# Column indexing of the weight operand in the spare matmuls at the tail of the layer kernel

A Trainium2 kernel in Tile, reviewed for correctness before it was run.

## The reference

~~~python
import math
import jax, jax.numpy as jnp
from jax import lax
import numpy as np
D_MODEL = 2048
BATCH = 1
SEQ = 256
DEPTH = 1
HEAD_DIM = 128
N_HEADS_A = 8
N_HEADS_B = 8
MIX_WIDTH = (N_HEADS_A + N_HEADS_B) * HEAD_DIM
KV_RANK = 256
IDX_HEADS = 16
IDX_DIM = 64
TOPK_MAX = 256
N_BUCKETS = 32
MAX_DISTANCE = 128
D_FF = 5632
CONV_WIDTH = 3
Q_BLOCK = 128
EPS = 1e-6
COL_SIZES = (
    N_HEADS_A * HEAD_DIM,
    KV_RANK,
    IDX_HEADS * IDX_DIM,
    IDX_DIM,
    IDX_HEADS,
    N_HEADS_B * HEAD_DIM,
    N_HEADS_B * HEAD_DIM,
    N_HEADS_B * HEAD_DIM,
    N_HEADS_B,
)
D_IN = sum(COL_SIZES)
kernel_name = 'hymba_dsa_fox_convffn_layer'
def rmsnorm(x, g):
    xf = x.astype(jnp.float32)
    y = xf * lax.rsqrt(jnp.mean(xf * xf, axis=-1, keepdims=True) + EPS)
    return (y * g.astype(jnp.float32)).astype(x.dtype)
def t5_bucket(n):
    max_exact = N_BUCKETS // 2
    nf = jnp.maximum(n, 1).astype(jnp.float32)
    large = max_exact + (jnp.log(nf / max_exact) / math.log(MAX_DISTANCE / max_exact)
                         * (N_BUCKETS - max_exact)).astype(jnp.int32)
    large = jnp.minimum(large, N_BUCKETS - 1)
    return jnp.where(n < max_exact, n, large)
def to_blocks(a):
    b, l = a.shape[0], a.shape[1]
    a = a.reshape((b, l // Q_BLOCK, Q_BLOCK) + a.shape[2:])
    return jnp.moveaxis(a, 1, 0)
def from_blocks(a):
    a = jnp.moveaxis(a, 0, 1)
    return a.reshape((a.shape[0], a.shape[1] * a.shape[2]) + a.shape[3:])
def dsa_mixer(q, c_kv, q_idx, k_idx, w_idx, w_uk, w_uv, t5_table):
    L = q.shape[1]
    nb = L // Q_BLOCK
    topk = min(TOPK_MAX, L // 4)
    key_pos = jnp.arange(L)
    q_lat = jnp.einsum('bthd,hdr->bthr', q, w_uk)
    def block(args):
        blk, ql, qi, wi = args
        t_pos = blk * Q_BLOCK + jnp.arange(Q_BLOCK)
        causal = key_pos[None, :] <= t_pos[:, None]
        dots = jnp.einsum('bthd,bsd->bths', qi, k_idx).astype(jnp.float32) * (IDX_DIM ** -0.5)
        score = jnp.einsum('bth,bths->bts', wi.astype(jnp.float32) * (IDX_HEADS ** -0.5),
                           jax.nn.relu(dots))
        score = jnp.where(causal[None], score, -jnp.inf)
        _, sel = lax.top_k(score, topk)
        c_sel = jax.vmap(lambda c, i: c[i])(c_kv, sel)
        dist = t_pos[None, :, None] - sel
        valid = dist >= 0
        bias = t5_table[t5_bucket(jnp.maximum(dist, 0))]
        logits = (jnp.einsum('bthr,btkr->bthk', ql, c_sel).astype(jnp.float32) * (HEAD_DIM ** -0.5)
                  + jnp.moveaxis(bias, -1, 2).astype(jnp.float32))
        logits = jnp.where(valid[:, :, None, :], logits, -jnp.inf)
        p = jax.nn.softmax(logits, axis=-1).astype(c_sel.dtype)
        return jnp.einsum('bthk,btkr->bthr', p, c_sel)
    o_lat = from_blocks(lax.map(block, (jnp.arange(nb), to_blocks(q_lat),
                                        to_blocks(q_idx), to_blocks(w_idx))))
    return jnp.einsum('bthr,hrd->bthd', o_lat, w_uv)
def fox_mixer(q, k, v, log_f):
    L = q.shape[1]
    nb = L // Q_BLOCK
    key_pos = jnp.arange(L)
    cum = jnp.cumsum(log_f.astype(jnp.float32), axis=1)
    cum_k = jnp.moveaxis(cum, 1, 2)
    def block(args):
        blk, qb, cq = args
        t_pos = blk * Q_BLOCK + jnp.arange(Q_BLOCK)
        causal = key_pos[None, :] <= t_pos[:, None]
        decay = jnp.moveaxis(cq, 1, 2)[..., None] - cum_k[:, :, None, :]
        logits = jnp.einsum('bthd,bshd->bhts', qb, k).astype(jnp.float32) * (HEAD_DIM ** -0.5) + decay
        logits = jnp.where(causal[None, None], logits, -jnp.inf)
        p = jax.nn.softmax(logits, axis=-1).astype(v.dtype)
        return jnp.einsum('bhts,bshd->bthd', p, v)
    return from_blocks(lax.map(block, (jnp.arange(nb), to_blocks(q), to_blocks(cum))))
def conv_ffn(h, w_up, conv_w, conv_b, w_down):
    L = h.shape[1]
    u = h @ w_up
    up = jnp.pad(u, ((0, 0), (CONV_WIDTH - 1, 0), (0, 0)))
    acc = conv_b
    for j in range(CONV_WIDTH):
        acc = acc + conv_w[j] * up[:, j:j + L]
    gate, val = jnp.split(acc, 2, axis=-1)
    return (jax.nn.silu(gate) * val) @ w_down
def setup_inputs(seed: int = 0) -> dict:
    key = jax.random.key(seed)
    ks = jax.random.split(key, 15)
    f32 = jnp.float32
    n = lambda k, s: jax.random.normal(k, s, f32)
    return {
        'x': n(ks[0], (BATCH, SEQ, D_MODEL)),
        'w_in': n(ks[1], (DEPTH, D_MODEL, D_IN)) * D_MODEL ** -0.5,
        'kv_norm_g': 1.0 + 0.02 * n(ks[2], (DEPTH, KV_RANK)),
        'w_uk': n(ks[3], (DEPTH, N_HEADS_A, HEAD_DIM, KV_RANK)) * KV_RANK ** -0.5,
        'w_uv': n(ks[4], (DEPTH, N_HEADS_A, KV_RANK, HEAD_DIM)) * KV_RANK ** -0.5,
        't5_table': 0.5 * n(ks[5], (N_BUCKETS, N_HEADS_A)),
        'fgate_b': 3.0 + 0.1 * n(ks[6], (DEPTH, N_HEADS_B)),
        'w_o': n(ks[7], (DEPTH, MIX_WIDTH, D_MODEL)) * MIX_WIDTH ** -0.5,
        'norm1_g': 1.0 + 0.02 * n(ks[8], (DEPTH, D_MODEL)),
        'norm2_g': 1.0 + 0.02 * n(ks[9], (DEPTH, D_MODEL)),
        'w_up': n(ks[10], (DEPTH, D_MODEL, 2 * D_FF)) * D_MODEL ** -0.5,
        'conv_w': 0.5 * n(ks[11], (DEPTH, CONV_WIDTH, 2 * D_FF)),
        'conv_b': 0.02 * n(ks[12], (DEPTH, 2 * D_FF)),
        'w_down': n(ks[13], (DEPTH, D_FF, D_MODEL)) * D_FF ** -0.5,
        'final_g': 1.0 + 0.02 * n(ks[14], (D_MODEL,)),
    }
def reference(x, w_in, kv_norm_g, w_uk, w_uv, t5_table, fgate_b, w_o, norm1_g, norm2_g,
              w_up, conv_w, conv_b, w_down, final_g):
    B, L, _ = x.shape
    split_points = [int(s) for s in np.cumsum(COL_SIZES)[:-1]]
    for l in range(DEPTH):
        h = rmsnorm(x, norm1_g[l])
        proj = h @ w_in[l]
        aq, akv, aiq, aik, aiw, bq, bk, bv, bf = jnp.split(proj, split_points, axis=-1)
        c_kv = rmsnorm(akv, kv_norm_g[l])
        o_a = dsa_mixer(aq.reshape(B, L, N_HEADS_A, HEAD_DIM), c_kv,
                        aiq.reshape(B, L, IDX_HEADS, IDX_DIM), aik, aiw,
                        w_uk[l], w_uv[l], t5_table)
        log_f = jax.nn.log_sigmoid(bf.astype(jnp.float32) + fgate_b[l].astype(jnp.float32))
        o_b = fox_mixer(bq.reshape(B, L, N_HEADS_B, HEAD_DIM),
                        bk.reshape(B, L, N_HEADS_B, HEAD_DIM),
                        bv.reshape(B, L, N_HEADS_B, HEAD_DIM), log_f)
        mix = jnp.concatenate([o_a.reshape(B, L, -1), o_b.reshape(B, L, -1)], axis=-1)
        x = x + mix @ w_o[l]
        x = x + conv_ffn(rmsnorm(x, norm2_g[l]), w_up[l], conv_w[l], conv_b[l], w_down[l])
    return rmsnorm(x, final_g)
_drawn_inputs = setup_inputs
def setup_inputs(seed=0):
    import zlib
    import numpy as np
    out = dict(_drawn_inputs(seed))
    spreads = {}
    factors = {'kv_norm_g': 8.0, 'fgate_b': 35.696, 'norm2_g': 4.828, 'conv_b': 4.455, 'final_g': 7.749}
    for name, (base, spread) in spreads.items():
        noise = np.random.default_rng([zlib.crc32(name.encode()), seed]).standard_normal(out[name].shape)
        drawn = base * np.exp(spread * noise) if base else spread * noise
        out[name] = __import__('jax').numpy.asarray(drawn.astype(out[name].dtype))
    for name, factor in factors.items():
        out[name] = (out[name] * factor).astype(out[name].dtype)
    return out
~~~

## The kernel before

This version read memory that it had not written, or went out of bounds:

~~~text
RuntimeError: Attempt to read data for sbuf tensor wh_11158 (id: 1626) accessed memory that's potentially conflicting with
  - wh_11047 (line 113, id: 1613)
~~~

~~~python
import math
from contextlib import ExitStack
import numpy as np
import concourse.bass as bass
import concourse.tile as tile
from concourse import mybir
from concourse._compat import with_exitstack
from concourse.masks import make_identity
F32 = mybir.dt.float32
F32R = mybir.dt.float32r
AF = mybir.ActivationFunctionType
ALU = mybir.AluOpType
T = 256
DM = 2048
KT = DM // 128
FF = 5632
FT = FF // 128
EPS = 1e-6
BIG = 1e30
HEADS = 8
NB, MAXD = 32, 128
G1, G2, GF, KVG, FB, CW, CB = 0, 16, 32, 48, 50, 51, 51 + 264
NVEC = CB + 88
NG = CW
SQ, TK, KV, SLE = 3000, 2600, 1500, 0
WARM = 9
SL = 1400
RAW, WB, LOOK = 3, 4, 2
MANUAL = ("PE", "Activation", "DVE", "Pool")
@with_exitstack
def layer(ctx: ExitStack, tc: tile.TileContext, xT: bass.AP, vec: bass.AP, onehot: bass.AP,
          table: bass.AP, win: bass.AP, wkv: bass.AP, wo: bass.AP, wup: bass.AP, wdn: bass.AP,
          out: bass.AP):
    nc = tc.nc
    pe, act, dve, pool = nc.tensor, nc.scalar, nc.vector, nc.gpsimd
    PSUM = bass.MemoryType.PSUM
    const = ctx.enter_context(tc.tile_pool(name="const", bufs=1))
    wpool = ctx.enter_context(tc.tile_pool(name="weights", bufs=1))
    tmp = ctx.enter_context(tc.tile_pool(name="tmp", bufs=2))
    psa = ctx.enter_context(tc.tile_pool(name="psa", bufs=3, space=PSUM))
    psb = ctx.enter_context(tc.tile_pool(name="psb", bufs=5, space=PSUM))
    dram = ctx.enter_context(tc.tile_pool(name="dram", bufs=1, space=bass.MemoryType.DRAM))
    ctx.enter_context(tc.manual_schedule(engines={getattr(mybir.EngineType, e) for e in MANUAL}))
    def f32(ap):
        return ap.bitcast(F32)
    clock = [0.0]
    queue = []
    def step(job):
        try:
            job[0] += next(job[1])
        except StopIteration:
            queue.remove(job)
    def due():
        return min(queue, key=lambda j: j[0])
    def tick(ns):
        clock[0] += ns
        while queue and due()[0] <= clock[0]:
            step(due())
    def advance():
        clock[0] = max(clock[0], due()[0])
        step(due())
    def later(gen, lag=0):
        job = [clock[0] + lag, gen]
        queue.append(job)
        return job
    def finish(*jobs):
        while any(j in queue for j in jobs):
            advance()
    def wait(*jobs):
        while any(j in queue for j in jobs):
            yield 200
    vt = const.tile([128, NVEC], F32, name="vt")
    x_sb = const.tile([128, KT, T], F32, name="x_sb")
    xg = const.tile([128, KT, 2, T], F32R, name="xg")
    ident = const.tile([128, 128], F32, name="ident")
    ones = const.tile([128, 2], F32, name="ones")
    mhalf = const.tile([128, 2], F32, name="mhalf")
    dve.memset(ones, 1.0)
    act.activation(mhalf, ones, AF.Copy, scale=-0.5)
    def split(h, l, src, scale=None, n=T):
        if scale is None:
            act.activation(h, src, AF.Copy)
            yield 250 + n * 0.85
            dve.tensor_sub(l, src, f32(h))
        else:
            act.activation(h, src, AF.Copy, scale=scale)
            yield 250 + n * 0.85
            dve.scalar_tensor_tensor(l, src, scale, f32(h), op0=ALU.mult, op1=ALU.subtract)
        yield 200 + n * 1.1
    class Stream:
        def __init__(self):
            self.loads, self.pieces, self.loaded, self.taken = [], [], 0, 0
            self.ready = {}
        def add(self, src, n, before=None, cuts=None):
            for o in range(0, n, 1024):
                self.pieces.append((len(self.loads), o, min(1024, n - o), before))
            self.loads.append((src, n, cuts))
        def load(self, upto):
            while self.loaded <= min(upto, len(self.loads) - 1):
                src, n, cuts = self.loads[self.loaded]
                raw = wpool.tile([128, 2048], F32, name="raw", bufs=RAW)
                self.loads[self.loaded] = raw
                cuts = cuts or [(0, n, None)]
                for o, e, other in cuts:
                    if other:
                        other()
                    nc.sync.dma_start(raw[:, o:e], src[:, o:e])
                self.loaded += 1
        def prepare(self, i):
            e, o, n, before = self.pieces[i]
            if o == 0:
                self.load(e + RAW - 1)
            wh = wpool.tile([128, 1024], F32R, name="wh", bufs=WB)
            wl = wpool.tile([128, 1024], F32R, name="wl", bufs=WB)
            raw = self.loads[e]
            xs = before(o // 1024) if before else []
            m = 512 if i < 2 else n
            for c in range(0, n, m):
                for k in xs[c // 512:(c + m) // 512]:
                    act.activation(xg[:, k, 0], x_sb[:, k], AF.Copy, scale=vt[:, G1 + k:G1 + k + 1])
                act.activation(wh[:, c:c + m], raw[:, o + c:o + c + m], AF.Copy)
            yield 300 + n * 0.85
            for c in range(0, n, m):
                for k in xs[c // 512:(c + m) // 512]:
                    dve.scalar_tensor_tensor(xg[:, k, 1], x_sb[:, k], vt[:, G1 + k:G1 + k + 1], f32(xg)[:, k, 0],
                                             op0=ALU.mult, op1=ALU.subtract)
                dve.tensor_sub(wl[:, c:c + m], raw[:, o + c:o + c + m], f32(wh)[:, c:c + m])
            self.ready[i] = (wh, wl)
        def take(self):
            i = self.taken
            self.taken += 1
            for n in range(LOOK + 1) if i == 0 else [LOOK]:
                if i + n < len(self.pieces):
                    later(self.prepare(i + n), 0 if i else 1200 * n)
            while i not in self.ready:
                advance()
            return self.ready.pop(i)
    ws = Stream()
    def mac(acc, wh, wl, r, first, last):
        pe.matmul(acc, wh, r, start=first, stop=False, skip_group_check=True)
        pe.matmul(acc[:, 0], wl, r[:, 0], start=False, stop=last, skip_group_check=True)
    def evict(acc, out=None):
        t = tmp.tile([128, T], F32, name="ev_t")
        act.activation(t, acc[:, 1], AF.Copy)
        yield 550
        u = tmp.tile([128, T], F32, name="ev_u", bufs=3) if out is None else out
        dve.tensor_add(u, acc[:, 0], t)
        yield 500
        return u
    def proj(n, rhs):
        acc = psa.tile([128, 2, T], F32, name="acc")
        for k in range(n):
            if k % 8 == 0:
                wh, wl = ws.take()
            c = slice(k % 8 * 128, k % 8 * 128 + 128)
            mac(acc, wh[:, c], wl[:, c], rhs(k), k == 0, k == n - 1)
            tick(325)
        return acc
    def xrhs(k):
        return xg[:, k]
    def square_sums(parts, sqsum, first, last):
        for tt in range(2):
            pe.matmul(parts[tt], sqsum[:, tt * 128:tt * 128 + 128], ones[:, 0:1], start=first, stop=last,
                      skip_group_check=True)
    def sum_banks():
        return [psb.tile([128, 512], F32, name="att")[:, 0:1] for _ in range(2)]
    def token_scale(sqsums, width):
        yield SL
        parts = sum_banks()
        for n, q in enumerate(sqsums):
            square_sums(parts, q, n == 0, n == len(sqsums) - 1)
        yield 700
        r = yield from inverse_root(parts, width)
        return r
    def inverse_root(parts, width):
        v = tmp.tile([128, 2], F32, name="ts_v")
        for tt in range(2):
            dve.tensor_scalar(v[:, tt:tt + 1], parts[tt], 1.0 / width, EPS, op0=ALU.mult, op1=ALU.add)
        yield 200
        r = tmp.tile([128, 2], F32, name="ts_r")
        e = tmp.tile([128, 2], F32, name="ts_e")
        pool.tensor_tensor(r, v, mhalf, op=ALU.pow)
        yield 850
        r2 = tmp.tile([128, 2], F32, name="ts_r2")
        dve.tensor_mul(e, r, r)
        dve.scalar_tensor_tensor(e, v, -0.5, e, op0=ALU.mult, op1=ALU.mult)
        dve.scalar_tensor_tensor(r2, e, 1.5, r, op0=ALU.add, op1=ALU.mult)
        yield 800
        return r2
    def along_free(r):
        yield SL
        ps = psb.tile([128, 512], F32, name="att")
        for tt in range(2):
            pe.matmul(ps[:, tt * 128:tt * 128 + 128], r[:, tt:tt + 1].to_broadcast([128, 128]), ident,
                      start=True, stop=True)
        yield 900
        return ps[:, :T]
    with ExitStack() as mctx:
        mixp = mctx.enter_context(tc.tile_pool(name="mixp", bufs=1))
        mix = mixp.tile([128, 16, 2, T], F32R, name="mix")
        with ExitStack() as actx:
            ap1 = actx.enter_context(tc.tile_pool(name="ap1", bufs=1))
            ap2 = actx.enter_context(tc.tile_pool(name="ap2", bufs=2))
            sq = ap1.tile([128, T], F32, name="sqsum", tag="tm")
            rs1 = ap1.tile([128, 2], F32, name="rs1")
            rb = ap1.tile([128, T], F32, name="rb")
            rbq = ap1.tile([128, T], F32, name="rbq")
            def squares(c):
                s4 = ap1.tile([128, 4, T], F32, name="s4", tag="e0")
                act.activation(s4, x_sb[:, 4 * c:4 * c + 4], AF.Square)
                yield 1200
                p4 = sq if c == 0 else tmp.tile([128, T], F32, name="p4", bufs=1)
                dve.tensor_reduce(p4, s4.rearrange("p k t -> p t k"), axis=mybir.AxisListType.X, op=ALU.add)
                yield 1300
                if c:
                    pool.tensor_add(sq, sq, p4)
                    yield 900
            def norm1():
                yield from wait(*sqjobs)
                r = yield from token_scale([sq], DM)
                dve.tensor_copy(rs1, r)
                ps = yield from along_free(r)
                act.activation(rb, ps, AF.Copy)
                act.activation(rbq, ps, AF.Copy, scale=128.0 ** -0.5)
                yield 900
            sqjobs = []
            def split_x(c):
                def before(n):
                    if n == 1:
                        sqjobs.append(later(squares(c), SQ))
                    return [4 * c + 2 * n, 4 * c + 2 * n + 1]
                return before
            def load_x(a, b):
                def go():
                    if a == 0:
                        nc.sync.dma_start(vt[:, :NG], vec[:, :NG])
                    nc.sync.dma_start(x_sb[:, a:b], xT[:, a:b])
                return go
            ws.add(win[0], 2048, split_x(0), [(0, 512, load_x(0, 1)), (512, 1024, load_x(1, 2)), (1024, 1536, load_x(2, 4)),
                                         (1536, 2048, None)])
            for c in range(1, 4):
                ws.add(win[c], 2048, split_x(c), [(0, 1024, load_x(4 * c, 4 * c + 2)),
                                                     (1024, 2048, load_x(4 * c + 2, 4 * c + 4))])
            for n in range(4, 35):
                if n == 33:
                    ws.add(wkv[0], 1024)
                ws.add(win[n], 2048)
            for pr in range(4):
                ws.add(win[35 + 2 * pr], 2048)
                if pr < 3:
                    ws.add(wkv[pr + 1], 1024)
                ws.add(win[36 + 2 * pr], 2048)
            for n in range(16):
                ws.add(wo[n], 2048)
            for n in range(88):
                ws.add(wup[n], 2048)
            for n in range(16):
                for c in (0, 2048, 4096):
                    m = min(2048, FF - c)
                    ws.add(wdn[n][:, c:c + m], m)
            ws.load(1)
            nc.sync.dma_start(vt[:, NG:], vec[:, NG:])
            make_identity(nc, ident)
            accs = [psa.tile([128, 2, T], F32, name="acc") for _ in range(3)]
            accs.append(psb.tile([128, 2, T], F32, name="att"))
            s = ap1.tile([128, T], F32, name="s")
            kx = ap1.tile([128, 2, 2, T], F32R, name="kx")
            sm = ap1.tile([128, T], F32, name="sm")
            tm = ap1.tile([128, 2, 128], F32, name="tm", tag="tm")
            tn = ap1.tile([128, 2, 8], F32, name="tn")
            nhl = ap1.tile([128, 2, T], F32R, name="nhl")
            dve.memset(f32(nhl), 0.0)
            identr = ap1.tile([128, 192], F32R, name="identr")
            pool.memset(f32(identr), 0.0)
            act.activation(identr[:, 64:192], ident, AF.Copy)
            warm = psb.tile([128, 512], F32, name="att")
            for _ in range(WARM):
                pe.matmul(warm, nhl[:, 0, :128], nhl.rearrange("p a t -> p (a t)"), start=True, stop=True)
            pool.memset(f32(kx), 0.0)
            pool.memset(sm, 0.0)
            def per_token():
                yield SL
                ps = psb.tile([128, 512], F32, name="att")
                for tt in range(2):
                    pe.transpose(ps[:, tt * 128:tt * 128 + 128], sm[:, tt * 128:tt * 128 + 128], ident)
                yield 700
                return ps[:, :256].rearrange("p (a c) -> p a c", a=2)
            def index_keys(acc):
                yield from evict(acc, s)
                yield from wait(n1)
                dve.tensor_mul(s, s, rb)
                yield 500
                dve.scalar_tensor_tensor(sm[64:80], s[64:80], 1.0 / 32.0, rb[64:80], op0=ALU.mult, op1=ALU.mult)
                yield from split(kx[0:64, 0, 0], kx[0:64, 1, 0], s[0:64])
                ps = yield from per_token()
                act.activation(tm, ps, AF.Copy)
                ps = psb.tile([128, 512], F32, name="att")
                pe.matmul(ps, identr[:, 0:128], kx[:, :, 0], start=True, stop=True)
                yield 700
                act.activation(kx[64:128, :, 1], ps[64:128].rearrange("p (a t) -> p a t", a=2), AF.Copy)
                yield 700
            def gates():
                yield from wait(mj)
                G = slice(96, 104)
                gw = ap1.tile([128, 5, T], F32, name="gw", tag="e0")
                z, ab, y, y2, pl = (gw[G, n] for n in range(5))
                e = ab
                P1, P2 = 1000, 900
                pool.tensor_scalar(z, s[G], vt[G, FB:FB + 1], None, op0=ALU.add)
                yield P1
                pool.tensor_scalar(y, z, -1.0, None, op0=ALU.mult)
                yield P1
                dve.tensor_tensor(ab, z, y, op=ALU.min)
                yield P2
                act.activation(e, ab, AF.Exp)
                yield 600
                pool.tensor_scalar(y2, e, 2.0, None, op0=ALU.add)
                yield P1
                dve.reciprocal(y, y2)
                yield 2500
                pool.tensor_mul(y, y, e)
                yield P2
                pool.tensor_mul(y2, y, y)
                yield P2
                pool.tensor_scalar(pl, y2, 2.0 / 17, 2.0 / 15, op0=ALU.mult, op1=ALU.add)
                yield P1
                for n in (13, 11, 9, 7, 5, 3, 1):
                    pool.tensor_mul(pl, pl, y2)
                    yield P2
                    pool.tensor_scalar(pl, pl, 2.0 / n, None, op0=ALU.add)
                    yield P1
                pool.tensor_mul(pl, pl, y)
                yield P2
                pool.tensor_scalar(z, z, -1.0, 0.0, op0=ALU.mult, op1=ALU.max)
                yield P1
                pool.tensor_add(pl, pl, z)
                pool.memset(ab, 1.0)
                yield P1
                dve.tensor_tensor_scan(sm[G], ab, pl, 0.0, ALU.mult, ALU.add)
                yield 900
                yield from split(nhl[:, 0], nhl[:, 1], sm)
                ps = yield from per_token()
                act.activation(tn, ps[:, :, 96:104], AF.Copy)
                yield 600
            av = ap1.tile([128, 4, T], F32, name="av", tag="e1")
            csq = [av[:, 2 + rt] for rt in range(2)]
            cT = ap1.tile([128, 2, 2, T], F32R, name="cT")
            def latent_half(rt, acc):
                yield from evict(acc, av[:, rt])
                yield from wait(n1)
                dve.tensor_mul(av[:, rt], av[:, rt], rb)
                yield 500
                act.activation(csq[rt], av[:, rt], AF.Square)
                yield 550
            def latent():
                yield from wait(*lj)
                r = yield from token_scale(csq, 256)
                rc = yield from along_free(r)
                for rt in range(2):
                    dve.scalar_tensor_tensor(av[:, rt], av[:, rt], vt[:, KVG + rt:KVG + rt + 1], rc,
                                             op0=ALU.mult, op1=ALU.mult)
                    yield 500
                for rt in range(2):
                    yield from split(cT[:, rt, 0], cT[:, rt, 1], av[:, rt])
            tdd = dram.tile([128, HEADS * 384], F32, name="tdd")
            td1 = dram.tile([HEADS, 384], F32, name="td1")
            def t5():
                oh = ap2.tile([NB, 384], F32, name="oh", tag="p")
                nc.sync.dma_start(oh, onehot)
                tb = ap2.tile([NB, HEADS], F32, name="tb", tag="st")
                nc.sync.dma_start(tb, table)
                yield 10000
                ps = psb.tile([128, 512], F32, name="att")
                pe.matmul(ps[:HEADS, :384], tb, oh, start=True, stop=True)
                yield 1000
                td = ap2.tile([HEADS, 384], F32, name="td", tag="p")
                act.activation(td, ps[:HEADS, :384], AF.Copy)
                yield 1000
                nc.sync.dma_start(td1, td)
                nc.sync.dma_start(tdd, bass.AP(tensor=td1.tensor, offset=td1.offset,
                                               ap=[[0, 128], [1, HEADS * 384]]))
            sc = ap1.tile([128, 384], F32, name="sc")
            def causal(t, fill):
                v = t[:, 128:384].rearrange("p (b j) -> p b j", b=2)
                pool.affine_select(v, v, pattern=[[0, 2], [-1, 128]], compare_op=ALU.is_ge, fill=fill,
                                   base=0, channel_multiplier=1)
            def query(acc, scale, box):
                u = None if scale is None else ap2.tile([128, T], F32, name="qf", bufs=3)
                u = yield from evict(acc, u)
                if scale is not None:
                    pool.tensor_mul(u, u, scale)
                    yield 850
                q = ap2.tile([128, 2, T], F32R, name="qk", bufs=4)
                yield from split(q[:, 0], q[:, 1], u)
                box += [q, u]
            def index_scores(i, acc):
                box = []
                yield from query(acc, None, box)
                qi = box[0]
                yield from wait(mj)
                if i:
                    yield from wait(ij[i - 1])
                yield SL
                for tt in (1, 0):
                    nk = 128 + 128 * tt
                    d = psb.tile([128, 512], F32, name="att")
                    dv = d[:, :2 * nk].rearrange("p (a k) -> p a k", a=2)
                    ts = slice(tt * 128, tt * 128 + 128)
                    pe.matmul(dv, qi[:, 0, ts], kx[:, 0, :, :nk], start=True, stop=False)
                    pe.matmul(dv, qi[:, 0, ts], kx[:, 1, :, :nk], start=False, stop=False)
                    pe.matmul(dv, qi[:, 1, ts], kx[:, 0, :, :nk], start=False, stop=True)
                    yield 300 + 2.7 * nk
                    rl = ap2.tile([128, 512], F32, name="rl", tag="kk", bufs=4)
                    act.activation(rl[:, :2 * nk], d[:, :2 * nk], AF.Relu)
                    yield 350 + 1.7 * nk
                    o = sc[:, 0:256] if tt else sc[:, 256:384]
                    for a in range(2):
                        w = tm[:, tt, 64 + 2 * i + a:65 + 2 * i + a]
                        r = rl[:, a * nk:a * nk + nk]
                        if i == 0 and a == 0:
                            dve.tensor_scalar(o, r, w, None, op0=ALU.mult)
                        else:
                            dve.scalar_tensor_tensor(o, r, w, o, op0=ALU.mult, op1=ALU.add)
            wk = ap1.tile([128, 384], F32, name="wk")
            m8 = ap1.tile([128, 16], F32, name="m8")
            mb = wk
            def topk():
                yield from wait(*ij)
                yield 800
                causal(sc, -3e38)
                yield 1000
                for r in range(8):
                    for tt in (1, 0):
                        c = slice(0, 256) if tt else slice(256, 384)
                        src = wk if r else sc
                        dve.max(m8[:, tt * 8:tt * 8 + 8], src[:, c])
                        dve.match_replace(wk[:, c], m8[:, tt * 8:tt * 8 + 8], src[:, c], -3e38)
                        yield TK
                dve.tensor_tensor(mb, wk, sc, op=ALU.is_equal)
                dve.tensor_scalar(mb, mb, -BIG, None, op0=ALU.mult)
            def head(q, k, comb, v, col, slot, slack):
                (q, qf), (k, kf), (v, vf) = q, k, v
                yield slack
                lg = psb.tile([128, 512], F32, name="att")
                pe.matmul(lg[:, 0:128], qf[:, 0:128], kf[:, 0:128], start=True, stop=True)
                o = lg[:, T:2 * T]
                pe.matmul(o, q[:, 0, 128:], k[:, 0], start=True, stop=False)
                pe.matmul(o, q[:, 0, 128:], k[:, 1], start=False, stop=False)
                pe.matmul(o, q[:, 1, 128:], k[:, 0], start=False, stop=True)
                yield 900
                p = ap2.tile([128, 384], F32, name="p")
                st = ap2.tile([128, 8], F32, name="st")
                parts = ((0, 256, 256, 0), (1, 0, 128, 256))
                for i, o, n, w in parts:
                    dve.tensor_tensor_reduce(out=p[:, w:w + n], in0=lg[:, o:o + n], in1=comb[:, w:w + n],
                                             op0=ALU.add, op1=ALU.min, scale=-1.0, scalar=3e38,
                                             accum_out=st[:, i:i + 1])
                yield 500
                for i, o, n, w in parts:
                    act.activation(p[:, w:w + n], p[:, w:w + n], AF.Exp, bias=st[:, i:i + 1], scale=-1.0,
                                   accum_out=st[:, 2 + i:3 + i])
                yield 1150
                dve.reciprocal(st[:, 4:6], st[:, 2:4])
                dve.tensor_scalar(p[:, 0:256], p[:, 0:256], st[:, 4:5], None, op0=ALU.mult)
                dve.tensor_scalar(p[:, 256:384], p[:, 256:384], st[:, 5:6], None, op0=ALU.mult)
                yield 900 + slack
                tp = psb.tile([128, 512], F32, name="att")
                for dst, s_ in ((0, 256), (128, 0), (256, 128)):
                    pe.transpose(tp[:, dst:dst + 128], p[:, s_:s_ + 128], ident)
                yield 950
                pt = ap1.tile([128, 2, 256], F32R, name="pt", tag=f"e{slot % 2}")
                ptf = ap2.tile([128, 128], F32, name="ptf")
                act.activation(pt[:, 0], tp[:, :256], AF.Copy)
                act.activation(ptf, tp[:, 256:384], AF.Copy)
                yield 500
                dve.tensor_sub(pt[:, 1], tp[:, :256], f32(pt)[:, 0])
                yield 500 + slack
                o = psb.tile([128, 512], F32, name="att")
                c = slice(col, col + 128)
                for n, (a, b) in enumerate(((0, 0), (0, 1), (1, 0))):
                    pe.matmul(o[:, :T], v[:, a, c], pt[:, b], start=(n == 0), stop=False, skip_group_check=True)
                pe.matmul(o[:, 128:T], vf[:, c], ptf, start=False, stop=True, skip_group_check=True)
                yield 900
                yield from split(mix[:, slot, 0], mix[:, slot, 1], o[:, :T])
            def keys_values(wh, wl, box):
                wh, wl = (w.rearrange("p (a m c) -> p a m c", a=2, m=2) for w in (wh, wl))
                os_ = []
                for hh in range(2):
                    c = slice(hh * 128, hh * 128 + 128)
                    o = psb.tile([128, 512], F32, name="att")
                    n = 0
                    for rt in range(2):
                        for w, b in ((wh, 0), (wh, 1), (wl, 0)):
                            pe.matmul(o[:, :T], w[:, 0, rt, c], cT[:, rt, b], start=(n == 0), stop=(n == 5))
                            n += 1
                    yield 900
                    t = ap2.tile([128, 2, T], F32R, name="kk", tag="kk", bufs=4)
                    tf = ap2.tile([128, 128], F32, name="kf", bufs=4)
                    box.append((t, tf))
                    yield from split(t[:, 0], t[:, 1], o[:, :T])
                    act.activation(tf, o[:, :128], AF.Copy)
                o = psb.tile([128, 512], F32, name="att")
                for tt in range(2):
                    ts = slice(tt * 128, tt * 128 + 128)
                    n = 0
                    for rt in range(2):
                        for w, b in ((wh, 0), (wh, 1), (wl, 0)):
                            pe.matmul(o[:, tt * T:tt * T + T], cT[:, rt, b, ts], w[:, 1, rt, :],
                                      start=(n == 0), stop=(n == 5))
                            n += 1
                yield 1600
                v = ap2.tile([128, 2, 256], F32R, name="v")
                vf = ap2.tile([128, 256], F32, name="vf")
                box.append((v, vf))
                act.activation(vf, o[:, T:], AF.Copy)
                yield from split(v[:, 0], v[:, 1], o[:, :T])
            later(t5(), 6000)
            for c in range(4):
                if c < 3:
                    for n in range(2):
                        wh, wl = ws.take()
                        for j in range(2):
                            for f in range(4):
                                w = slice((4 * j + f) * 128, (4 * j + f) * 128 + 128)
                                k = 4 * c + 2 * n + j
                                mac(accs[f], wh[:, w], wl[:, w], xg[:, k], k == 0, False)
                                tick(325)
                else:
                    p = [ws.take(), ws.take()]
                    n1 = later(norm1())
                    for f, js in ((0, (0, 1)), (1, (0, 1)), (0, (2, 3)), (1, (2, 3)), (2, range(4)), (3, range(4))):
                        for j in js:
                            wh, wl = p[j // 2]
                            w = slice((j % 2 * 4 + f) * 128, (j % 2 * 4 + f) * 128 + 128)
                            mac(accs[f], wh[:, w], wl[:, w], xg[:, 12 + j], False, j == 3)
                            tick(325)
                        if 3 not in js:
                            continue
                        if f == 0:
                            mj = later(index_keys(accs[0]))
                            later(gates(), 1000)
                        elif f == 3:
                            ij = [later(index_scores(0, accs[3]))]
                        else:
                            lj = (lj if f == 2 else []) + [later(latent_half(f - 1, accs[f]))]
            lat = later(latent(), 1000)
            for i in range(1, 8):
                ij.append(later(index_scores(i, proj(KT, xrhs))))
            tk = later(topk())
            def values(accs, v):
                act.activation(v[1], accs[1][:, 0], AF.Copy, scale=rs1[:, 1:2])
                yield from split(v[0][:, 0], v[0][:, 1], accs[0][:, 0], rs1[:, 0:1])
            def decay(cb, h):
                nk = psb.tile([128, 512], F32, name="att")
                sel = identr[:, 160 + h:161 + h].to_broadcast([128, 128])
                pe.matmul(nk[:, :T], sel, nhl[:, 0], start=True, stop=False)
                pe.matmul(nk[:, :T], sel, nhl[:, 1], start=False, stop=True)
                yield 500
                for tt, w, n in ((1, 0, 256), (0, 256, 128)):
                    dve.tensor_scalar(cb[:, w:w + n], nk[:, :n], tn[:, tt, h:h + 1], None, op0=ALU.subtract)
                yield 800
                causal(cb, -BIG)
            def head_b(acc, qbox, qjob, cb, djob, v, vjob, col, slot):
                box = []
                yield from query(acc, rb, box)
                yield from wait(qjob, djob, vjob)
                yield from head(qbox, box, cb, v, col, slot, SL)
            for pr in range(4):
                accs = [psa.tile([128, 2, T], F32, name="acc") for _ in range(2)]
                for k in range(KT):
                    if k % 4 == 0:
                        wh, wl = ws.take()
                    c = slice(k % 4 * 256, k % 4 * 256 + 256)
                    for tt in range(2):
                        ts = slice(tt * 128, tt * 128 + 128)
                        a = accs[tt][:, 0]
                        pe.matmul(a, xg[:, k, 0, ts], wh[:, c], start=(k == 0), stop=False)
                        pe.matmul(a, xg[:, k, 0, ts], wl[:, c], start=False, stop=False)
                        pe.matmul(a, xg[:, k, 1, ts], wh[:, c], start=False, stop=(k == KT - 1))
                        tick(327)
                v = (ap2.tile([128, 2, 256], F32R, name="v"), ap2.tile([128, 256], F32, name="vf"))
                vjob = later(values(accs, v))
                for hh in range(2):
                    h = 2 * pr + hh
                    cb = ap2.tile([128, 384], F32, name="comb")
                    djob = later(decay(cb, h), 1000)
                    if h == 7:
                        finish(lat)
                        kv = []
                        kvjob = later(keys_values(*ws.take(), kv), KV)
                    acc = proj(KT, xrhs)
                    qbox = []
                    qjob = later(query(acc, rbq, qbox))
                    acc = proj(KT, xrhs)
                    later(head_b(acc, qbox, qjob, cb, djob, v, vjob, hh * 128, h))
            def bias(cb, h):
                for w, n, j in ((0, 256, 0), (256, 128, 128)):
                    nc.sync.dma_start(cb[:, w:w + n], bass.AP(
                        tensor=tdd.tensor, offset=tdd.offset + h * 384 + 127 + j, ap=[[HEADS * 384 - 1, 128], [1, n]]))
                yield 4000
                pool.tensor_add(cb, cb, mb)
            def head_a(acc, cb, bjob, kv, kvjob, hh, slot):
                box = []
                yield from query(acc, rbq, box)
                yield from wait(bjob, kvjob)
                yield from head(box, kv[hh], cb, kv[2], hh * 128, slot, SL if slot < 14 else SLE)
            finish(tk)
            jobs = []
            for pr in range(4):
                for hh in range(2):
                    h = 2 * pr + hh
                    cb = ap2.tile([128, 384], F32, name="comb")
                    bjob = later(bias(cb, h))
                    acc = proj(KT, xrhs)
                    jobs.append(later(head_a(acc, cb, bjob, kv, kvjob, hh, 8 + h)))
                    if hh == 0 and pr < 3:
                        kv2 = []
                        kvjob2 = later(keys_values(*ws.take(), kv2), 2500)
                kv, kvjob = kv2, kvjob2
            wo_accs = [psa.tile([128, 2, T], F32, name="acc") for _ in range(2)]
            last = []
            for o in range(2):
                for k in range(14):
                    if k % 8 == 0:
                        wh, wl = ws.take()
                    c = slice(k % 8 * 128, k % 8 * 128 + 128)
                    if k > 7:
                        finish(jobs[k - 8])
                    mac(wo_accs[o], wh[:, c], wl[:, c], mix[:, k], k == 0, False)
                    tick(325)
                last.append((wh, wl))
            for k in (14, 15):
                finish(jobs[k - 8])
                for o, (wh, wl) in enumerate(last):
                    c = slice((k - 8) * 128, (k - 7) * 128)
                    mac(wo_accs[o], wh[:, c], wl[:, c], mix[:, k], False, k == 15)
                    tick(325)
        ssq = const.tile([128, T], F32, name="ssq")
        def residual(o, acc, up):
            u = yield from evict(acc)
            x = x_sb[:, o]
            dve.tensor_add(x, x, u)
            yield 500
            if up:
                yield from split(xg[:, o, 0], xg[:, o, 1], x, vt[:, G2 + o:G2 + o + 1])
            q = tmp.tile([128, T], F32, name="p4", bufs=1)
            act.activation(ssq if o == 0 else q, x, AF.Square)
            yield 550
            if o:
                pool.tensor_add(ssq, ssq, q)
                yield 850
            if not up:
                dve.tensor_scalar(x, x, vt[:, GF + o:GF + o + 1], None, op0=ALU.mult)
        xj = [later(residual(o, wo_accs[o], True), 200 * o) for o in range(2)]
        for o in range(2, 16):
            xj.append(later(residual(o, proj(KT, lambda k: mix[:, k]), True)))
    with ExitStack() as fctx:
        fp = fctx.enter_context(tc.tile_pool(name="fp", bufs=1))
        fw = fctx.enter_context(tc.tile_pool(name="fw", bufs=2))
        rb2 = fp.tile([128, T], F32, name="rb2")
        def norm2():
            yield from wait(*xj)
            r = yield from token_scale([ssq], DM)
            ps = yield from along_free(r)
            act.activation(rb2, ps, AF.Copy)
            yield 550
        n2 = later(norm2())
        g = fp.tile([128, FT, 2, T], F32R, name="g")
        us = [fp.tile([128, T + 2], F32, name=f"us{n}") for n in range(2)]
        for u in us:
            pool.memset(u[:, 0:2], 0.0)
        def conv(f, acc, gate):
            s_ = yield from evict(acc)
            yield from wait(n2)
            u = us[f % 2]
            pool.tensor_mul(u[:, 2:], s_, rb2)
            yield 850
            c = fw.tile([128, T], F32, name=f"conv{f % 2}", tag=f"conv{f % 2}", bufs=2 - f % 2)
            act.activation(c, u[:, 2:], AF.Identity, scale=vt[:, CW + 3 * f + 2:CW + 3 * f + 3],
                           bias=vt[:, CB + f:CB + f + 1])
            yield 550
            for j in (1, 0):
                dve.scalar_tensor_tensor(c, u[:, j:j + T], vt[:, CW + 3 * f + j:CW + 3 * f + j + 1], c,
                                         op0=ALU.mult, op1=ALU.add)
            yield 900
            if gate is None:
                act.activation(c, c, AF.Silu)
                yield 550
                boxes[f].append(c)
            else:
                gj, gbox = gate
                yield from wait(gj)
                pool.tensor_mul(c, gbox[0], c)
                yield 850
                yield from split(g[:, f // 2, 0], g[:, f // 2, 1], c)
        boxes = {}
        gj = []
        def hrhs(k):
            finish(xj[k])
            return xg[:, k]
        for i in range(FT):
            boxes[2 * i] = []
            gate = later(conv(2 * i, proj(KT, hrhs), None))
            gj.append(later(conv(2 * i + 1, proj(KT, hrhs), (gate, boxes[2 * i]))))
        def grhs(k):
            finish(gj[k])
            return g[:, k]
        oj = []
        for o in range(15):
            oj.append(later(residual(o, proj(FT, grhs), False)))
        gb = fw.tile([128, 512], mybir.dt.bfloat16, name="gb", tag="conv0", bufs=2)
        act.activation(gb, f32(g)[:, 0:2].rearrange("p k a t -> p (k a t)")[:, 0:512], AF.Copy)
        zz = fw.tile([128, 256], F32R, name="zz", tag="conv1", bufs=1)
        dve.memset(f32(zz), 0.0)
        acc = psa.tile([128, 2, T], F32, name="acc")[:, 0]
        for k in range(FT):
            if k % 8 == 0:
                wh, wl = ws.take()
            w = slice(k % 8 * 128, k % 8 * 128 + 128)
            pe.matmul(acc, wh[:, w], g[:, k, 0], start=(k == 0), stop=False)
            pe.matmul(acc, wh[:, w], g[:, k, 1], start=False, stop=False)
            pe.matmul(acc, wl[:, w], g[:, k, 0], start=False, stop=(k == FT - 1))
            tick(327)
            if k == FT - 8:
                finish(*oj)
                parts = sum_banks()
                square_sums(parts, ssq, True, False)
        x = x_sb[:, 15]
        dve.tensor_add(x, acc, x)
        q = tmp.tile([128, T], F32, name="p4", bufs=1)
        dve.tensor_mul(q, x, x)
        square_sums(parts, q, False, True)
        box = []
        def norm3():
            r = yield from inverse_root(parts, DM)
            ps = yield from along_free(r)
            box.append(ps)
        n3 = later(norm3())
        dve.tensor_scalar(x, x, vt[:, GF + 15:GF + 16], None, op0=ALU.mult)
        finish(n3)
        rb3 = box[0]
        spare = psb.tile([128, 512], F32, name="att")
        for j in range(6):
            pe.matmul(spare, wh[:, j * 128:j * 128 + 128], g[:, j], start=True, stop=True)
        for j in range(6):
            pe.matmul(spare, gb[:, 0:128], gb, start=True, stop=True)
        for j in range(6):
            pe.matmul(spare[:, :256], wh[:, j * 128:j * 128 + 128], zz, start=True, stop=True)
        for j in range(6):
            pe.matmul(spare, wh[:, j * 128:j * 128 + 128], xg[:, j], start=True, stop=True)
        for a, b in ((0, 1), (1, 2), (2, 4), (4, 8), (8, 12), (12, 16)):
            dve.tensor_tensor(x_sb[:, a:b], rb3[:, None, :].to_broadcast([128, b - a, T]), x_sb[:, a:b], op=ALU.mult)
            nc.sync.dma_start(out[:, a:b], x_sb[:, a:b])
def _bucket(n):
    n = np.asarray(n)
    ex = NB // 2
    nf = np.maximum(n, 1).astype(np.float32)
    large = ex + (np.log(nf / np.float32(ex)) / np.float32(math.log(MAXD / ex))
                  * np.float32(NB - ex)).astype(np.int32)
    return np.where(n < ex, n, np.minimum(large, NB - 1))
def _layout(i):
    f = lambda n: np.asarray(i[n])
    asc = np.ascontiguousarray
    def tiles(w, n):
        k, c = w.shape
        return asc(w.reshape(k // 128, 128, c // n, n).transpose(2, 1, 0, 3).reshape(c // n, 128, k // 128 * n))
    def cols(v):
        return v.reshape(-1, 128).T
    w = f("w_in")[0]
    cut = np.cumsum([1024, 256, 1024, 64, 16, 1024, 1024, 1024])
    aq, akv, aiq, aik, aiw, bq, bk, bv, bf = np.split(w, cut, axis=1)
    misc = np.zeros((DM, 128), np.float32)
    misc[:, 0:64], misc[:, 64:80], misc[:, 96:104] = aik, aiw, bf
    bqt, bkt = tiles(bq, 128), tiles(bk, 128)
    bvt = tiles(bv, 256).reshape(4, 128, 2, 2048).transpose(0, 2, 1, 3)
    aiqt = tiles(aiq, 128)
    first = np.concatenate([tiles(misc, 128), tiles(akv, 128), aiqt[:1]])
    first = first.reshape(4, 128, 4, 4, 128).transpose(2, 1, 3, 0, 4).reshape(4, 128, 2048)
    parts = [first, aiqt[1:]]
    for p in range(4):
        parts += [bvt[p], bqt[2 * p:2 * p + 1], bkt[2 * p:2 * p + 1], bqt[2 * p + 1:2 * p + 2], bkt[2 * p + 1:2 * p + 2]]
    parts.append(tiles(aq, 128))
    win = asc(np.concatenate(parts))
    uk = f("w_uk")[0].reshape(4, 2, 128, 2, 128).transpose(0, 4, 3, 1, 2)
    uv = f("w_uv")[0].reshape(4, 2, 2, 128, 128).transpose(0, 3, 2, 1, 4)
    wkv = asc(np.stack([uk, uv], axis=2).reshape(4, 128, 1024))
    wo = f("w_o")[0]
    wo = tiles(np.concatenate([wo[1024:], wo[:1024]]), 128)
    def pairs(a):
        s = a.shape[:-1]
        return np.swapaxes(a.reshape(s + (2, FT, 128)), -3, -2).reshape(s + (2 * FF,))
    wup = tiles(pairs(f("w_up")[0]), 128)
    wdn = tiles(f("w_down")[0], 128)
    vec = np.zeros((128, NVEC), np.float32)
    vec[:, G1:G1 + 16], vec[:, G2:G2 + 16], vec[:, GF:GF + 16] = (
        cols(f("norm1_g")[0]), cols(f("norm2_g")[0]), cols(f("final_g")))
    vec[:, KVG:KVG + 2] = cols(f("kv_norm_g")[0])
    vec[96:104, FB] = f("fgate_b")[0]
    vec[:, CW:CW + 264] = pairs(f("conv_w")[0]).reshape(3, 88, 128).transpose(2, 1, 0).reshape(128, 264)
    vec[:, CB:CB + 88] = cols(pairs(f("conv_b")[0]))
    dist = np.maximum(255 - np.arange(384), 0)
    onehot = (np.arange(NB)[:, None] == _bucket(dist)[None]).astype(np.float32)
    xT = asc(f("x")[0].T.reshape(KT, 128, T).transpose(1, 0, 2))
    return {"xT": xT, "vec": vec, "onehot": onehot, "table": asc(f("t5_table")), "win": win, "wkv": wkv,
            "wo": wo, "wup": wup, "wdn": wdn}
def kernel(**inputs):
    import concourse.bacc as _bacc
    import concourse.tile as _tile
    from concourse.bass_utils import run_bass_kernel_spmd as _run
    arrays = _layout(inputs)
    nc = _bacc.Bacc("TRN2", target_bir_lowering=False, num_devices=1)
    args = [nc.dram_tensor(n, a.shape, mybir.dt.from_np(a.dtype), kind="ExternalInput").ap()
            for n, a in arrays.items()]
    args.append(nc.dram_tensor("out", (128, KT, T), F32, kind="ExternalOutput").ap())
    with _tile.TileContext(nc) as tc:
        layer(tc, *args)
    r = _run(nc, [arrays], core_ids=[0])
    got = r.results[0]["out"]
    return np.ascontiguousarray(got.transpose(2, 1, 0).reshape(1, T, DM))
~~~

## The change

After the last down-projection tile, the kernel issues four groups of six extra matmuls into a PSUM tile called `spare` while the final normalisation is multiplied in and stored. Three of the groups take 128-column slices of the last prepared weight piece `wh` as their stationary operand. The change wraps the slice index with `j % 4`, so these matmuls reuse the four blocks that the last piece contains. The layer's result is meant to stay the same.

~~~diff
--- before.py
+++ after.py
@@ -740,15 +740,15 @@
         finish(n3)
         rb3 = box[0]
         spare = psb.tile([128, 512], F32, name="att")
         for j in range(6):
-            pe.matmul(spare, wh[:, j * 128:j * 128 + 128], g[:, j], start=True, stop=True)
+            pe.matmul(spare, wh[:, j % 4 * 128:j % 4 * 128 + 128], g[:, j], start=True, stop=True)
         for j in range(6):
             pe.matmul(spare, gb[:, 0:128], gb, start=True, stop=True)
         for j in range(6):
-            pe.matmul(spare[:, :256], wh[:, j * 128:j * 128 + 128], zz, start=True, stop=True)
+            pe.matmul(spare[:, :256], wh[:, j % 4 * 128:j % 4 * 128 + 128], zz, start=True, stop=True)
         for j in range(6):
-            pe.matmul(spare, wh[:, j * 128:j * 128 + 128], xg[:, j], start=True, stop=True)
+            pe.matmul(spare, wh[:, j % 4 * 128:j % 4 * 128 + 128], xg[:, j], start=True, stop=True)
         for a, b in ((0, 1), (1, 2), (2, 4), (4, 8), (8, 12), (12, 16)):
             dve.tensor_tensor(x_sb[:, a:b], rb3[:, None, :].to_broadcast([128, b - a, T]), x_sb[:, a:b], op=ALU.mult)
             nc.sync.dma_start(out[:, a:b], x_sb[:, a:b])
 def _bucket(n):
~~~

## The check

The check is the build for the chip, then a run in the instruction-level simulator with its race detector on. The run must end, and the outputs must be finite and agree with the reference within bounds. The ways it can end:

A. it passes
B. a data race: two accesses to the same memory (SBUF, PSUM or DRAM) that nothing orders, a PSUM bank conflict among them
C. a semaphore race: a wait that different increments can meet, or an increment or clear that is not ordered with a wait and can change what the wait sees
D. deadlock or hang: instructions wait on each other for ever, whether the build finds the cycle, the simulator stops, or the run times out
E. NaN or inf turns up in an output or on the way
F. wrong values: finite, but they differ from the reference by more than the check allows
G. a read of memory that was never written or still holds another tile's data, or an access out of bounds
H. the build refuses the kernel: no space, an operand or instruction that the hardware rules do not allow, or a check of the builder such as low-precision accumulation
I. the chip stops the program with an error

## The review, before the run

**Last weight piece (the changed operand).** The tail reads the `wh` left by `if k % 8 == 0: wh, wl = ws.take()`. With `FT = 44` the final take is at k = 40. A `wdn` row tile is loaded as 2048 + 2048 + 1536 columns, and `add` cuts it into pieces of 1024, 1024, 1024, 1024, 1024 and 512. The last piece therefore has n = 512, and `prepare` writes only `wh[:, 0:512]` of a [128, 1024] tile.

The old slices for j = 4 and 5 covered columns 512 to 767. Those bytes still belonged to an earlier `wh` in one of the four slots, which is exactly the reported conflict. With `j % 4` the highest column is 3·128 + 128 = 512. All three groups that use `wh` were changed; the fourth uses `gb`. No later `take` exists, so nothing reuses the slot while these reads are pending.

**Other uses of short pieces.** The real loop at k = 40..43 reads columns 0 to 511. `proj(FT, grhs)` uses the same slicing for o < 15. The `wkv` pieces are a full 1024 columns. None overruns.

**Operands of the spare matmuls that the old stop may have hidden.**
- `g[:, j]`, j = 0..5: both halves are written by `split(g[:, f // 2, 0], g[:, f // 2, 1], c)`. The `finish(gj[k])` calls for o = 0 traced those jobs long before.
- `gb`: 512 bf16 elements, 1024 bytes, the same size as a `conv0` tile. One activation writes all of it from the first 512 of 1024 flattened elements of `g[:, 0:2]`.
- `zz`: all 256 columns are zeroed through the f32 view, as with `nhl`, which also feeds F32R matmuls. It fits its `conv1` slot, and all conv jobs are finished by then.
- `xg[:, j]`, j = 0..5: both halves are last written by `residual(..., True)`, and nothing writes them afterwards.

**Shapes and build rules.** Each spare matmul has at most 512 output columns in one f32 bank. A [128, 512] output against a [128, 2, 256] moving operand is already used by `pe.matmul(ps, identr[:, 0:128], kx[:, :, 0], ...)`. Operand dtypes agree within each matmul. The previous version was stopped by a memory-read check, apparently in the simulator; the change alters only slice starts, so tile sizes and slot counts are unchanged.

**PSUM.** At the tail `psb` holds two `parts` banks, the bank behind `rb3`, and `spare`: four of five. The Trainium skill's page "PSUM — Partial Sum Buffer" makes TensorE and VectorE on the same bank and quadrant a collision. Here PE writes `spare` while DVE reads `rb3`, which is still live and so has another bank. Each spare matmul has `start=True, stop=True`, nothing reads the result, and the writes follow one another on one engine.

**Final output.** `finish(n3)` fills `box[0]` before it is used. `finish(*oj)` precedes `square_sums(parts, ssq, True, False)`, so `ssq` has tiles 0 to 14; `q` adds tile 15 before its `GF` scaling. Each output DMA reads the x_sb slice that the DVE multiply just wrote, an ordinary tracked dependency. The spare matmuls write no tensor on this path.

**Numerics.** The hi/lo splits, top-k selection and gate series are unchanged. With `fgate_b` near 107, `exp(-|z|)` underflows to zero and the log-gate stays finite. `spare` mixes only finite data and is discarded.

**Races and hangs.** The PE, ACT, DVE and Pool orders are unchanged. The altered reads have the same producer, the ACT copy into `wh`, which the real k = 40 matmul already waited for.

**Least trusted place.** That is the rest of the tail after the old stopping point: the `gb`, `zz` and `xg` groups running beside the closing multiply and stores. The final comparison comes after that stop too, so the unchanged body's numerics carry the remaining risk.

Chances: A 0.90, B 0.02, C 0.01, D 0.01, E 0.01, F 0.02, G 0.02, H 0.01, I 0.00.

Forecast: A.

## The result

The version passed the check. It also gave the right result on a Trainium2 chip.

## Why

**The stationary operand in the tail.** The run before the change decides this place. Its message says that a read of `wh_11158` touched memory that may conflict with `wh_11047`, another tile of the same name. Only the bounds of these slices differ between the two versions, and the new one passes.

The sizes agree with that message. `FF` is 5632, so a `wdn` row is loaded as 2048, 2048 and 1536 columns. `add` cuts these into five pieces of 1024 and one of 512. In the last loop `if k % 8 == 0: wh, wl = ws.take()` fires last at k = 40, so `wh` is the 512-column piece. `prepare` writes it with n = 512, although the tile is [128, 1024].

The old `wh[:, j * 128:j * 128 + 128]` at j = 4 and j = 5 covered columns 512 to 767, which that piece never wrote. The wrapped index ends at 3·128 + 128 = 512. All three groups that read `wh` had the same slice, and all three were changed. Leaving the `zz` or the `xg` group as it was would have kept the same read at j = 4 (not run).

**Slot reuse behind the reads.** `take` queues a `prepare` only under `if i + n < len(self.pieces)`. After the last piece nothing more is written into a `wh` slot, so the late matmuls cannot meet a new tenant. The real matmuls at k = 40 to 43 already read the same 512 columns.

**The other spare operands.** `gb` is 512 bf16 elements, 1024 bytes, as large as a `conv0` tile, and one activation fills it. `zz` is cleared over all 256 columns by `dve.memset(f32(zz), 0.0)`. The halves of `g[:, j]` and `xg[:, j]` come from `split`, and those jobs were finished through `finish(gj[k])` and `finish(xj[k])` well before the tail.

**Accumulation of the final square sums.** `square_sums(parts, ssq, True, False)` opens a group at k = `FT - 8`, and `square_sums(parts, q, False, True)` closes it after the projection. `sum_banks` gives each half its own `[128, 512]` tile, hence its own bank. With both columns in one bank, the second `start=True` would have cleared the first column's bits and the closing matmul would have overwritten its partial sum. That is the zero-region rule of the Trainium skill's page "PSUM — Partial Sum Buffer". This variant was not run. The projection in between accumulates in a `psa` bank.

**`spare` beside `rb3`.** While the PE writes `spare`, the vector engine may be reading `rb3`. Both are `att` tiles. The tail has two `parts` tiles, `rb3` and `spare`, four against five slots, and `rb3`, which is still live, keeps its own bank. `spare` is never read, and its matmuls follow one another on one engine.

**Completeness of the sum.** `finish(*oj)` stands before the first `square_sums` on `parts`, so `ssq` holds the squares of tiles 0 to 14. Tile 15 enters through `q`, taken from `x` before the multiply by `GF`. Squaring after that multiply would have put scaled values into the mean (not run).

**Not settled.** The message does not say which of the three groups made the refused read; in code order the `g` group comes first. No run shows how close the outputs lie to the bounds, or what the spare matmuls contribute to speed.

## On a chip

A simulator pass does not show real engine timing, under which TensorE and VectorE touching one PSUM bank and quadrant together would raise an error; the Trainium skill's page "PSUM — Partial Sum Buffer" says so, and the code keeps `spare` and `rb3` in separate banks. Here the version also gave the right result on a Trainium2 chip; nothing shown tells how many chip runs that was.

## The review in hindsight

The forecast was right. The deciding step was to size the last piece: "The last piece therefore has n = 512, and `prepare` writes only `wh[:, 0:512]` of a [128, 1024] tile." That explains the old message and shows that the wrapped index stops exactly at the written edge.

The review then did what an earlier stop calls for: it checked the code that the old run may never have reached, namely the matmuls on `gb`, `zz` and `xg` and the closing multiply and stores, and with it the banks of `rb3` and `spare` and the final sum, whose matmuls stand before `spare` in the PE's order. It also closed slot reuse with "No later `take` exists". The passing run bears these out. There is no real flaw; it could have quoted `if i + n < len(self.pieces)` as the line that rules out a further write into a `wh` slot.

## What to carry to other kernels

When a tile has a fixed size but its last instance is filled only in part, check every later read against the written width, not the tile's width, including reads whose result is thrown away. Work out the width from the dimension that does not divide evenly: here 5632 columns in pieces of 1024 leave 512. When a fix removes an early stop, change every copy of the faulty slice and trace the code behind the stop as if it were new.
